# A change to a kernel

A Trainium2 kernel in Tile. Each change is traced through the code before it is run; then its result is given, and at the end why.

## The inputs

From the reference program:

~~~python
D_MODEL = 1024
BATCH = 1
SEQ = 512
DEPTH = 2
N_MIXERS = 2
CHUNK = 64
A_HEADS = 8
A_DK = 128
A_DV = 128
A_CONV = 5
A_W = A_HEADS * A_DK
A_VW = A_HEADS * A_DV
A_CONV_CH = 2 * A_W + A_VW
A_IN = 2 * A_W + 2 * A_VW + 4 * A_HEADS
B_HEADS = 4
B_DK = 128
B_DV = 256
B_RANK = 16
B_TAU = 16.0
B_KW = B_HEADS * B_DK
B_VW = B_HEADS * B_DV
B_IN = 2 * B_KW + 2 * B_VW + 2 * B_RANK
D_FF = 4 * D_MODEL
DEEPNORM_ALPHA = (2 * DEPTH) ** 0.25
DEEPNORM_BETA = (8 * DEPTH) ** -0.25
LN_EPS = 1e-5
RMS_EPS = 1e-6
N_A_LAYERS = (DEPTH + 1) // 2
N_B_LAYERS = DEPTH // 2
kernel_name = "hybrid_gdn_gla_deepnorm_encoder"
F32 = jnp.float32
_drawn_inputs = setup_inputs
def setup_inputs(seed: int = 0) -> dict:
    key = jax.random.key(seed)
    ks = jax.random.split(key, 20)
    nrm = jax.random.normal
    x = nrm(ks[0], (BATCH, SEQ, D_MODEL), F32)
    a_w_in = nrm(ks[1], (N_A_LAYERS, D_MODEL, A_IN), F32) * D_MODEL ** -0.5
    a_conv = nrm(ks[2], (N_A_LAYERS, A_CONV, A_CONV_CH), F32) * A_CONV ** -0.5
    a_alog = jnp.log(jax.random.uniform(ks[3], (N_A_LAYERS, 2, A_HEADS), F32, 1.0, 16.0))
    dt = jnp.exp(jax.random.uniform(ks[4], (N_A_LAYERS, 2, A_HEADS), F32, math.log(1e-3), math.log(1e-1)))
    a_dt_bias = dt + jnp.log(-jnp.expm1(-dt))
    a_norm_g = 1.0 + 0.02 * nrm(ks[5], (N_A_LAYERS, A_DV), F32)
    a_w_out = nrm(ks[6], (N_A_LAYERS, A_VW, D_MODEL), F32) * (A_VW ** -0.5 * DEEPNORM_BETA)
    b_w_in = nrm(ks[7], (N_B_LAYERS, D_MODEL, B_IN), F32) * D_MODEL ** -0.5
    b_gate_w2 = nrm(ks[8], (N_B_LAYERS, 2, B_RANK, B_KW), F32) * B_RANK ** -0.5
    b_gate_b = 0.1 * nrm(ks[9], (N_B_LAYERS, 2, B_KW), F32)
    b_norm_g = 1.0 + 0.02 * nrm(ks[10], (N_B_LAYERS, B_DV), F32)
    b_w_out = nrm(ks[11], (N_B_LAYERS, B_VW, D_MODEL), F32) * (B_VW ** -0.5 * DEEPNORM_BETA)
    ln1_g = 1.0 + 0.02 * nrm(ks[12], (DEPTH, D_MODEL), F32)
    ln1_b = 0.02 * nrm(ks[13], (DEPTH, D_MODEL), F32)
    mlp_w1 = nrm(ks[14], (DEPTH, D_MODEL, D_FF), F32) * D_MODEL ** -0.5
    mlp_w2 = nrm(ks[15], (DEPTH, D_FF, D_MODEL), F32) * (D_FF ** -0.5 * DEEPNORM_BETA)
    ln2_g = 1.0 + 0.02 * nrm(ks[16], (DEPTH, D_MODEL), F32)
    ln2_b = 0.02 * nrm(ks[17], (DEPTH, D_MODEL), F32)
    return {"x": x, "a_w_in": a_w_in, "a_conv": a_conv, "a_alog": a_alog, "a_dt_bias": a_dt_bias,
            "a_norm_g": a_norm_g, "a_w_out": a_w_out, "b_w_in": b_w_in, "b_gate_w2": b_gate_w2,
            "b_gate_b": b_gate_b, "b_norm_g": b_norm_g, "b_w_out": b_w_out, "ln1_g": ln1_g,
            "ln1_b": ln1_b, "mlp_w1": mlp_w1, "mlp_w2": mlp_w2, "ln2_g": ln2_g, "ln2_b": ln2_b}
def setup_inputs(seed=0):
    import zlib
    import numpy as np
    out = dict(_drawn_inputs(seed))
    spreads = {}
    factors = {'a_norm_g': 8.0, 'b_gate_b': 6.308, 'b_norm_g': 8.0}
    for name, (base, spread) in spreads.items():
        noise = np.random.default_rng([zlib.crc32(name.encode()), seed]).standard_normal(out[name].shape)
        drawn = base * np.exp(spread * noise) if base else spread * noise
        out[name] = __import__('jax').numpy.asarray(drawn.astype(out[name].dtype))
    for name, factor in factors.items():
        out[name] = (out[name] * factor).astype(out[name].dtype)
    return out
~~~

## The kernel

This version passes the check below. Parts that the changes do not touch are left out, as marked.

~~~python
import contextlib
import math
import numpy as np
import concourse.bass as bass
from concourse import mybir
from concourse.masks import make_identity
F32 = mybir.dt.float32
F32R = mybir.dt.float32r
BF16 = mybir.dt.bfloat16
F16 = mybir.dt.float16
AF = mybir.ActivationFunctionType
ALU = mybir.AluOpType
AX = mybir.AxisListType
PSUM = bass.MemoryType.PSUM
P = 128
S = 512
D = 1024
KT = D // P
NT = S // P
FF = 4096
ALPHA = 4.0 ** 0.25
LN_EPS = 1e-5
RMS_EPS = 1e-6
class Ctx:
    def __init__(self, tc, nc, pools):
        self.tc, self.nc = tc, nc
        self.const, self.big, self.wst, self.whl, self.small = pools
        nc_ = nc
        self.ident = self.const.tile([P, P], F32, name="ident")
        make_identity(nc_, self.ident[:, :])
        self.xth = self.xtl = self.xt = None
        self.dma_i = 0
        nc.scalar.preload_act_table_set("natural_log_exp_and_others")
    def dma(self, out, in_):
        self.dma_i += 1
        eng = self.nc.sync
        eng.dma_start(out, in_)
    def exp_ln_after(self, ins):
        with self.tc.issue_after(ins.ins):
            self.nc.scalar.preload_act_table_set("natural_log_exp_and_others")
    @contextlib.contextmanager
    def banks(self, **bufs):
        with contextlib.ExitStack() as es:
            self.psum = {tag: es.enter_context(self.tc.tile_pool(name="ps" + tag, bufs=n, space=PSUM))
                         for tag, n in bufs.items()}
            yield
    def bank(self, shape, dt, name, tag):
        return self.psum[tag].tile(list(shape), dt, name=name, tag=tag)
    def split(self, src, shape, pool=None):
        nc = self.nc
        if pool is None:
            hi = self.whl.tile(shape, F32R, name="wh", tag="wh")
            lo = self.whl.tile(shape, F32R, name="wl", tag="wl")
        else:
            hi = pool[0].tile(shape, F32R, name="wxh", tag="wxh", bufs=pool[1])
            lo = pool[0].tile(shape, F32R, name="wxl", tag="wxl", bufs=pool[1])
        nc.scalar.copy(hi, src)
        nc.vector.tensor_tensor(lo, src, hi.bitcast(F32), ALU.subtract)
        return hi, lo
    def wcols(self, w, c0, n=P, pool=None):
        st = self.wst.tile([P, KT, n], F32, name="wst", tag="wst")
        self.dma(st, w[:, c0:c0 + n].rearrange("(k p) n -> p k n", p=P))
        return self.split(st, [P, KT, n], pool)
    def wrows(self, w, r0, c0, pool=None):
        st = self.wst.tile([P, 2, 512], F32, name="wst", tag="wst")
        self.dma(st, w[r0:r0 + 2 * P, c0:c0 + 512].rearrange("(k p) n -> p k n", p=P))
        return self.split(st, [P, 2, 512], pool)
    def mm3(self, ps, ah, al, bh, bl, start, stop):
        mm = self.nc.tensor.matmul
        mm(ps, ah, bh, start=start, stop=False)
        mm(ps, ah, bl, start=False, stop=False)
        mm(ps, al, bh, start=False, stop=stop)
    def proj_cm(self, w, c0, tag, n=P, name="pj"):
        wh, wl = self.wcols(w, c0, n)
        ps = self.bank([P, S], F32, name=name, tag=tag)
        for k in range(KT):
            self.mm3(ps[:n, :], wh[:, k, :], wl[:, k, :], self.xth[:, k, :], self.xtl[:, k, :],
                     k == 0, k == KT - 1)
        return ps
    def proj_halves(self, specs):
        out = [self.bank([P, S], F32, name=name, tag=tag) for _, name, tag in specs]
        for hf in range(2):
            sl = slice(hf * 256, hf * 256 + 256)
            for ps, ((wh, wl), _, _) in zip(out, specs):
                n = wh.shape[-1]
                for k in range(KT):
                    self.mm3(ps[:n, sl], wh[:, k, :], wl[:, k, :], self.xth[:, k, sl], self.xtl[:, k, sl],
                             k == 0, k == KT - 1)
        return out
    def new_x(self):
        self.xth = self.big.tile([P, KT, S], F32R, name="xth", tag="xth")
        self.xtl = self.big.tile([P, KT, S], F32R, name="xtl", tag="xtl")
    def xpose(self, t, src, tags=("tp",)):
        nc = self.nc
        for q in range(2):
            ps = self.bank([P, 4, P], F32, name="tp", tag=tags[(2 * t + q) % len(tags)])
            for i in range(4):
                k = 4 * q + i
                nc.tensor.transpose(ps[:, i, :], src[:, k * P:(k + 1) * P], self.ident)
            hi = self.xth[:, 4 * q:4 * q + 4, t * P:(t + 1) * P]
            lo = self.xtl[:, 4 * q:4 * q + 4, t * P:(t + 1) * P]
            nc.scalar.copy(hi, ps)
            nc.vector.tensor_tensor(lo, ps, hi.bitcast(F32), ALU.subtract)
    def rsqrt(self, out, x, n, scale, eps):
        nc = self.nc
        v = self.small.tile([P, n], F32, name="rsv", tag="rsv")
        y = self.small.tile([P, n], F32, name="rsy", tag="rsy")
        t = self.small.tile([P, n], F32, name="rst", tag="rst")
        nc.vector.tensor_scalar(v, x, scale, eps, ALU.mult, ALU.add)
        nc.scalar.activation(y, v, AF.Ln)
        nc.scalar.activation(y, y, AF.Exp, scale=-0.5)
        nc.vector.tensor_tensor(t, y, y, ALU.mult)
        nc.vector.tensor_tensor(t, t, v, ALU.mult)
        nc.vector.tensor_scalar(t, t, -0.5, 1.5, ALU.mult, ALU.add)
        nc.vector.tensor_tensor(out, y, t, ALU.mult)
    def load_ln(self, g, b, tile):
        out = []
        for i in range(4):
            t = tile(i)
            src = (g, b)[i // 2]
            self.nc.gpsimd.dma_start(t, src[512 * (i % 2):512 * (i % 2) + 512].partition_broadcast(P))
            out.append(t)
        return out
    def layernorm(self, z, out, par, last=False):
        nc = self.nc
        st = self.small.tile([P, 2, 6], F32, name="bst", tag="bst")
        mv = self.small.tile([P, 2], F32, name="bmv", tag="bmv")
        rstd = self.small.tile([P, 1], F32, name="rstd", tag="rstd")
# ... lines 129 to 140 left out
    def new_xt(self):
        self.xt = [self.big.tile([P, D], F32, name=f"xt{t}", tag=f"xt{t}") for t in range(NT)]
    def xh(self, t):
        return [self.xt[t][:, 0:512], self.xt[t][:, 512:1024]]
    def out_part(self, w, ks, lhs, z, tag, hf):
        nc = self.nc
        ws = [self.wrows(w, k * P, hf * 512) for k in ks[::2]]
        for t in range(NT):
            ps = self.bank([P, 512], F32, name="oa", tag=tag)
            sl = slice(t * P, (t + 1) * P)
            for i, k in enumerate(ks):
                ah, al = lhs(k, sl)
                wh, wl = ws[i // 2]
                self.mm3(ps, ah, al, wh[:, i % 2, :], wl[:, i % 2, :], i == 0, i == len(ks) - 1)
            nc.vector.scalar_tensor_tensor(z[t][hf], z[t][hf], ALPHA, ps, ALU.mult, ALU.add)
# ... lines 156 to 171 left out
def mlp(c, w1, w2, g, b, out=None, extra=None):
    tc, nc = c.tc, c.nc
    G = 4
    GF = FF // G // P
    with c.banks(pj=2, ac=4, tp=2), tc.tile_pool(name="mlp", bufs=2) as pool:
        wx = (pool, 5)
        par = c.load_ln(g, b, lambda i: pool.tile([P, 512], F32, name=f"ln{i}", bufs=1))
        def act(ps, ah, al):
            r = pool.tile([P, S], F32, name="r", tag="r")
            nc.scalar.activation(r, ps, AF.Relu)
            nc.vector.tensor_tensor(r, r, r, ALU.mult)
            nc.scalar.copy(ah, r)
            nc.vector.tensor_tensor(al, r, ah.bitcast(F32), ALU.subtract)
        def first(gi):
            ah = pool.tile([P, GF, S], F32R, name="ah", tag="ah")
            al = pool.tile([P, GF, S], F32R, name="al", tag="al")
            f0 = 0
            if gi == 0:
                f0 = 4
                specs = [(c.wcols(w1, f * P, pool=wx if f == 3 else None), "pj", ("pj", "pj", "ac", "ac")[f]) for f in range(f0)]
                for f, ps in enumerate(c.proj_halves(specs)):
                    act(ps, ah[:, f, :], al[:, f, :])
            for f in range(f0, GF):
                act(c.proj_cm(w1, (gi * GF + f) * P, "pj"), ah[:, f, :], al[:, f, :])
            return ah, al
        def evac(gi, t, hf, ps):
            xs = c.xh(t)[hf]
            if gi == 0:
                nc.vector.scalar_tensor_tensor(xs, xs, ALPHA, ps, ALU.mult, ALU.add)
            else:
                nc.vector.tensor_tensor(xs, xs, ps, ALU.add)
        def second(gi, ah, al):
            for hf in range(2):
# ... lines 205 to 215 left out
        def last(gi, ah, al):
            ws = [c.wrows(w2, (gi * GF + 2 * (i % 4)) * P, i // 4 * 512, pool=wx if i >= 3 else None) for i in range(8)]
            if out is None:
                c.new_x()
            for t in range(NT):
# ... lines 221 to 228 left out
                if out is None:
                    c.xpose(t, c.xt[t])
                else:
                    nc.sync.dma_start(out[t * P:(t + 1) * P, :], c.xt[t])
        prev = first(0)
        if extra:
            extra(lambda: pool.tile([P, P], F32, name="tmp", tag="tmp", bufs=2))
# ... lines 236 to 240 left out
def load_x(c, x, tags):
    c.new_xt()
    c.new_x()
    for t in range(NT):
        c.dma(c.xt[t], x[t * P:(t + 1) * P, :])
    for t in range(NT):
        c.xpose(t, c.xt[t], tags)
def sel_masks(c, pool, tmp):
# ... lines 249 to 251 left out
    for w in (1, 2, 4, 8, 16, 32, 64, 128):
        f = tmp().rearrange("p (a b) -> p a b", b=w)
        nc.gpsimd.memset(f, 1.0)
        if w < P:
            nc.gpsimd.affine_select(out=f, in_=f, compare_op=ALU.is_ge, fill=0.0, base=0,
                                    pattern=[[-w, P // w], [0, w]], channel_multiplier=1)
            nc.gpsimd.affine_select(out=f, in_=f, compare_op=ALU.is_ge, fill=0.0, base=w - 1,
                                    pattern=[[w, P // w], [0, w]], channel_multiplier=-1)
        fl = f.rearrange("p a b -> p (a b)")
        if w != 2:
            m = pool.tile([P, P], mybir.dt.uint8, name=f"mu{w}", tag=f"mu{w}", bufs=1)
            if w == 1:
                nc.vector.tensor_copy(m, fl)
            else:
                nc.vector.tensor_tensor(m, fl, prev, ALU.subtract)
            out[w // 2] = m
        prev = fl
    return out
B_H, B_DV = 4, 256
class GlaConst:
    def __init__(self, c, pool, gate_b, norm_g, tmp):
        nc = c.nc
        self.masks = sel_masks(c, pool, tmp)
        self.gb = pool.tile([P, 2, B_H], F32, name="gb", bufs=1)
        nc.gpsimd.dma_start(self.gb, gate_b.rearrange("n (h p) -> p n h", p=P), allow_slow_non_contiguous=True)
        self.ngb = pool.tile([P, 2, B_H], F32, name="ngb", bufs=1)
        nc.gpsimd.tensor_scalar(self.ngb, self.gb, -1.0, None, ALU.mult)
        self.gbc = pool.tile([P, B_DV], F32, name="gbc", bufs=1)
        nc.gpsimd.dma_start(self.gbc, norm_g.partition_broadcast(P))
def gla(c, gc, w_in, gate_w2, w_out, ln_g, ln_b):
    tc, nc = c.tc, c.nc
    H = B_H
    with c.banks(pj=2, ac=4, tp=2), tc.tile_pool(name="gla", bufs=2) as pool:
        oth = pool.tile([P, KT, S], F32R, name="oth", tag="oth", bufs=1)
        otl = pool.tile([P, KT, S], F32R, name="otl", tag="otl", bufs=1)
        gst = c.wst.tile([P, KT, 48], F32, name="gst", tag="wst")
        nc.vector.memset(gst, 0.0)
        base = 2 * H * P + 2 * H * B_DV
        for d in range(2):
            c.dma(gst[:, :, 32 * d:32 * d + 16], w_in[:, base + 16 * d:base + 16 * d + 16].rearrange("(k p) n -> p k n", p=P))
        gwh, gwl = c.split(gst, [P, KT, 48])
        specs = [((gwh, gwl), "gps", "ac")]
        specs += [(c.wcols(w_in, c0), nm, "pj") for c0, nm in ((0, "pjq"), (H * P, "pjk"))]
        gps, *qk0 = c.proj_halves(specs)
        glh = pool.tile([48, S], F32R, name="glh", tag="glh", bufs=1)
        gll = pool.tile([48, S], F32R, name="gll", tag="gll", bufs=1)
        nc.scalar.copy(glh, gps[:48, :])
        nc.vector.tensor_tensor(gll, gps[:48, :], glh.bitcast(F32), ALU.subtract)
        w2f = c.wst.tile([48, S], F32, name="w2f", tag="wst")
        nc.vector.memset(w2f, 0.0)
        for d in range(2):
            c.dma(w2f[32 * d:32 * d + 16, :], gate_w2[d])
        w2h = pool.tile([48, S], F32R, name="w2h", tag="w2h", bufs=1)
        w2l = pool.tile([48, S], F32R, name="w2l", tag="w2l", bufs=1)
        nc.scalar.copy(w2h, w2f)
        nc.vector.tensor_tensor(w2l, w2f, w2h.bitcast(F32), ALU.subtract)
        par = c.load_ln(ln_g, ln_b, lambda i: pool.tile([P, 512], F32, name=f"ln{i}", bufs=1))
        g = (glh, gll, w2h, w2l, gc.gb, gc.ngb, gc.gbc)
# ... lines 310 to 313 left out
        for h in range(H):
            heads[h].mix()
            if h + 1 < H:
                heads[h + 1].project()
            else:
                for hf in range(2):
                    c.out_part(w_out, list(range(2 * h)), lhs, z, "pj", hf)
# ... lines 321 to 323 left out
def gla_vr(c, pool, w_in, c0, name):
    parts = []
    for q in range(2):
        st = c.wst.tile([P, 4, B_DV], F32, name="wst", tag="wst")
# ... lines 328 to 331 left out
        ps = c.bank([P, 2, B_DV], F32, name=name, tag="pj")
# ... lines 333 to 340 left out
class GlaHead:
    def __init__(self, c, pool, h, w_in, gates, masks, oth, otl):
        self.c, self.pool, self.h, self.w_in = c, pool, h, w_in
        self.gates, self.masks, self.oth, self.otl = gates, masks, oth, otl
    def t2(self, name, bufs=2):
        return self.pool.tile([P, S], F32, name=name, tag=name, bufs=bufs)
    def project(self, qk=None):
        c, pool, h, w_in = self.c, self.pool, self.h, self.w_in
        V, A = c.nc.vector, c.nc.scalar
        H = B_H
        glh, gll, w2h, w2l, gb, ngb, gbc = self.gates
        self.A = []
        for d in range(2):
            ps = c.bank([P, S], F32, name="lg", tag="ac")
            rows = slice(32 * d, 32 * d + 16)
            c.mm3(ps, w2h[rows, h * P:(h + 1) * P], w2l[rows, h * P:(h + 1) * P], glh[rows, :], gll[rows, :], True, True)
            e = self.t2("ge", 1)
            A.activation(e, ps, AF.Abs, bias=gb[:, d, h:h + 1])
            A.activation(e, e, AF.Exp, scale=-1.0)
            A.activation(e, e, AF.Ln, bias=1.0)
            r = self.t2("gr", 1)
            A.activation(r, ps, AF.Relu, bias=ngb[:, d, h:h + 1], scale=-1.0)
            V.tensor_tensor(r, r, e, ALU.add)
            a = self.t2(f"a{d}")
            A.activation(a, r, AF.Exp, scale=-1.0 / 16.0)
            self.A.append(a)
        qps = qk[0] if qk else c.proj_cm(w_in, h * P, "pj", name="pjq")
        self.q = self.t2("q")
        A.mul(self.q, qps, float(P) ** -0.5)
        kps = qk[1] if qk else c.proj_cm(w_in, H * P + h * P, "pj", name="pjk")
        self.k = self.t2("k")
        A.copy(self.k, kps)
        self.v = pool.tile([P, NT, B_DV], F32, name="v", tag="v", bufs=2)
        for i, ps in enumerate(gla_vr(c, pool, w_in, 2 * H * P + h * B_DV, "pjv")):
            A.copy(self.v[:, 2 * i:2 * i + 2, :], ps)
        self.sr = sr = pool.tile([P, NT, B_DV], F32, name="sr", tag="sr", bufs=2)
        for i, ps in enumerate(gla_vr(c, pool, w_in, 2 * H * P + H * B_DV + h * B_DV, "pjr")):
            last = A.activation(sr[:, 2 * i:2 * i + 2, :], ps, AF.Silu)
        c.exp_ln_after(last)
        c.nc.gpsimd.tensor_tensor(sr, sr, gbc.unsqueeze(1).to_broadcast([P, NT, B_DV]), ALU.mult)
    def mix(self):
        c, pool, q, k, v = self.c, self.pool, self.q, self.k, self.v
        V, A, T, G = c.nc.vector, c.nc.scalar, c.nc.tensor, c.nc.gpsimd
        t2 = self.t2
        PF, SB = self.A
        SF, PB = t2("SF", 1), t2("PB", 1)
        c.nc.gpsimd.memset(SF, 1.0)
        c.nc.gpsimd.memset(PB, 1.0)
        sc = pool.tile([P, NT, P], F32, name="sc", tag="sc", bufs=1)
        def blk(t, s):
            return t.rearrange("p (b two s) -> p b two s", two=2, s=s)
        def score(kh, qh):
            ps = c.bank([P, NT, P], F32, name="scp", tag="ac")
            for n in range(NT):
                sl = slice(n * P, (n + 1) * P)
                T.matmul(ps[:, n, :], kh[:, sl], qh[:, sl], start=True, stop=True)
            return ps
        def bm(s):
            return self.masks[s].unsqueeze(1).to_broadcast([P, NT, P])
        k2 = t2("kh")
        A.mul(k2, k, 2.0)
        s = 1
        while s < P:
            qh = t2("qh")
            V.tensor_tensor(blk(qh, s)[:, :, 1, :], blk(q, s)[:, :, 1, :], blk(PF, s)[:, :, 1, :], ALU.mult)
            V.tensor_tensor(blk(qh, s)[:, :, 0, :], blk(q, s)[:, :, 0, :], blk(SB, s)[:, :, 0, :], ALU.mult)
            if s > 1:
                kh = t2("kh")
                V.tensor_tensor(blk(kh, s)[:, :, 0, :], blk(k, s)[:, :, 0, :], blk(SF, s)[:, :, 0, :], ALU.mult)
                V.tensor_tensor(blk(kh, s)[:, :, 1, :], blk(k, s)[:, :, 1, :], blk(PB, s)[:, :, 1, :], ALU.mult)
            else:
                kh = k
            ps = score(kh, qh)
            if s == 1:
                A.copy(sc, ps)
                V.copy_predicated(sc, bm(0), score(k2, q))
            else:
                V.copy_predicated(sc, bm(s), ps)
            nb = S // (2 * s)
            def bc(t, half, idx):
                return blk(t, s)[:, :, half, idx:idx + 1].to_broadcast([P, nb, s])
            G.tensor_tensor(blk(SF, s)[:, :, 0, :], blk(SF, s)[:, :, 0, :], bc(PF, 1, s - 1), ALU.mult)
            G.tensor_tensor(blk(PB, s)[:, :, 1, :], blk(PB, s)[:, :, 1, :], bc(SB, 0, 0), ALU.mult)
# ... lines 424 to 426 left out
        def kdec(t, name):
            kd = t2("qh")
            V.tensor_tensor(kd, k, t, ALU.mult)
            ps = c.bank([P, NT, P], F32, name="kdp", tag="ac")
            for n in range(NT):
                T.transpose(ps[:, n, :], kd[:, n * P:(n + 1) * P], c.ident)
            o = pool.tile([P, NT, P], F32, name=name, tag=name, bufs=1)
            A.copy(o, ps)
            return o
        states = []
        for d, (dec, tot) in enumerate(((SF, lambda n: PF[:, n * P + P - 1:n * P + P]), (PB, lambda n: SB[:, n * P:n * P + 1]))):
            kd = kdec(dec, f"kdt{d}")
            st = {}
            order = list(range(NT)) if d == 0 else list(range(NT))[::-1]
            cur = None
            for n, nx in zip(order[:-1], order[1:]):
                ps = c.bank([P, B_DV], F32, name="stp", tag="ac")
                T.matmul(ps, kd[:, n, :], v[:, n, :], start=True, stop=True)
                nw = pool.tile([P, B_DV], F32, name=f"st{d}", tag=f"st{d}", bufs=3)
                if cur is None:
                    A.copy(nw, ps)
                else:
                    V.scalar_tensor_tensor(nw, cur, tot(n), ps, ALU.mult, ALU.add)
                st[nx] = cur = nw
            states.append(st)
        qd = []
        for d, t in enumerate((PF, SB)):
            x = t2("kh")
            V.tensor_tensor(x, q, t, ALU.mult)
            qd.append(x)
        self.ss = c.small.tile([P, NT], F32, name="ss", tag="ss")
        self.ob = []
        for n in range(NT):
            sl = slice(n * P, (n + 1) * P)
            ops = c.bank([P, B_DV], F32, name="op", tag="ac")
            mm = [(sc[:, n, :], v[:, n, :])] + [(qd[d][:, sl], states[d][n]) for d in range(2) if n in states[d]]
            for i, (l, r) in enumerate(mm):
                T.matmul(ops, l, r, start=i == 0, stop=i == len(mm) - 1)
            o = pool.tile([P, B_DV], F32, name="o", tag="o", bufs=4)
            A.copy(o, ops)
            sq = pool.tile([P, B_DV], F32, name="sq", tag="sq", bufs=1)
            A.activation(sq, o, AF.Square, accum_out=self.ss[:, n:n + 1])
            self.ob.append(o)
    def finish(self):
        c, h = self.c, self.h
        V, A, T = c.nc.vector, c.nc.scalar, c.nc.tensor
        rs = c.small.tile([P, NT], F32, name="rs", tag="rs")
        c.rsqrt(rs, self.ss, NT, 1.0 / B_DV, RMS_EPS)
        for n, o in enumerate(self.ob):
            V.scalar_tensor_tensor(o, o, rs[:, n:n + 1], self.sr[:, n, :], ALU.mult, ALU.mult)
        for i in range(2):
            ps = c.bank([P, NT, P], F32, name="otp", tag="tp")
            for n in range(NT):
                T.transpose(ps[:, n, :], self.ob[n][:, i * P:(i + 1) * P], c.ident)
            hi = self.oth[:, 2 * h + i, :].rearrange("p (n t) -> p n t", n=NT)
            lo = self.otl[:, 2 * h + i, :].rearrange("p (n t) -> p n t", n=NT)
            A.copy(hi, ps)
            V.tensor_tensor(lo, ps, hi.bitcast(F32), ALU.subtract)
A_H = 8
NEG = -1e30
class GdnConst:
    def __init__(self, c, pool, w_in, a_log, dt_bias, conv_w, norm_g):
        nc = c.nc
        G, V = nc.gpsimd, nc.vector
        def f32t(name):
            return pool.tile([P, P], F32, name=name, tag="cf", bufs=2)
        def tri(fwd, strict, fill_keep, fill_drop, out):
            t = f32t("tri")
            G.memset(t, fill_keep)
            G.affine_select(out=t, in_=t, compare_op=ALU.is_gt if strict else ALU.is_ge, fill=fill_drop, base=0,
                            pattern=[[1 if fwd else -1, P]], channel_multiplier=-1 if fwd else 1)
            V.tensor_copy(out, t)
        self.cum = [pool.tile([P, P], F32, name=f"cum{d}", bufs=1) for d in range(2)]
        self.mi = [pool.tile([P, P], BF16, name=f"mi{d}", bufs=1) for d in range(2)]
        self.ms = [pool.tile([P, P], BF16, name=f"ms{d}", bufs=1) for d in range(2)]
        for d in range(2):
            tri(d == 0, False, 1.0, 0.0, self.cum[d])
            tri(d == 0, False, 0.0, NEG, self.mi[d])
            tri(d == 0, True, 0.0, NEG, self.ms[d])
        self.ones = pool.tile([P, P], F32, name="ones", bufs=1)
        V.memset(self.ones, 1.0)
        self.idb = pool.tile([P, P], BF16, name="idb", bufs=1)
        V.tensor_copy(self.idb, c.ident)
        self.idh = pool.tile([P, P], F16, name="idh", bufs=1)
        V.tensor_copy(self.idh, c.ident)
        self.same8 = pool.tile([P, P], F16, name="same8", bufs=1)
        self.off = {}
        prev = None
        for w in (8, 16, 32, 64):
            f = f32t("blk")
            G.memset(f, 1.0)
            fv = f.rearrange("p (a b) -> p a b", b=w)
            G.affine_select(out=fv, in_=fv, compare_op=ALU.is_ge, fill=0.0, base=0,
                            pattern=[[-w, P // w], [0, w]], channel_multiplier=1)
            G.affine_select(out=fv, in_=fv, compare_op=ALU.is_ge, fill=0.0, base=w - 1,
                            pattern=[[w, P // w], [0, w]], channel_multiplier=-1)
            if w == 8:
                V.tensor_copy(self.same8, f)
            else:
                m = pool.tile([P, P], F16, name=f"off{w // 2}", bufs=1)
# ... lines 527 to 530 left out
        for s in (8, 16, 32, 64):
            self.pz[s] = pool.tile([P, 2 * NT, P], F16, name=f"pz{s}", bufs=1)
            G.memset(self.pz[s], 0.0)
        ic = f32t("ic")
        V.tensor_reduce(ic[:, :8], c.ident.rearrange("p (b c) -> p c b", c=8), AX.X, ALU.add)
        self.ic = pool.tile([P, 8], F16, name="icc", bufs=1)
        V.tensor_copy(self.ic, ic[:, :8])
        sf = pool.tile([12, 4, P], F32, name="self", tag="E", bufs=2)
        G.memset(sf, 0.0)
        for s in range(3):
            G.affine_select(out=sf, in_=sf, compare_op=ALU.not_equal, fill=1.0, base=-4 * s,
                            pattern=[[-1, 4], [0, P]], channel_multiplier=1)
        self.sel = pool.tile([12, 4, P], BF16, name="sel", bufs=1)
        V.tensor_copy(self.sel, sf)
        cw = pool.tile([120, P], F32, name="cw0", tag="cf", bufs=2)
        nc.scalar.dma_start(cw, conv_w.rearrange("k (t p) -> (k t) p", p=P))
        ps = c.bank([P, P], F32, name="cwp", tag="tp")
        nc.tensor.transpose(ps[:, :120], cw, c.ident[:120, :120])
        self.cw = pool.tile([P, 5, 24], F32, name="cw", bufs=1)
        V.tensor_copy(self.cw, ps[:, :120].rearrange("p (k t) -> p k t", k=5))
        self.ng = pool.tile([P, 1], F32, name="ng", bufs=1)
        nc.scalar.dma_start(self.ng, norm_g.unsqueeze(1), allow_slow_non_contiguous=True)
        M = 4 * A_H
        st = c.wst.tile([P, KT, M], F32, name="bst", tag="wst")
        b0 = 4 * A_H * P
        c.dma(st, w_in[:, b0:b0 + M].rearrange("(k p) n -> p k n", p=P))
        bia = pool.tile([P, 2 * A_H], F32, name="bia", bufs=1)
        coef = pool.tile([P, 2 * A_H], F32, name="coef", bufs=1)
        G.dma_start(bia, dt_bias.rearrange("d h -> (d h)").partition_broadcast(P))
        G.dma_start(coef, a_log.rearrange("d h -> (d h)").partition_broadcast(P))
        nc.scalar.activation(coef, coef, AF.Exp)
        wh, wl = c.split(st, [P, KT, M])
        ps = c.bank([P, S], F32, name="bap", tag="pj")
        for k in range(KT):
            c.mm3(ps[:M, :], wh[:, k, :], wl[:, k, :], c.xth[:, k, :], c.xtl[:, k, :], k == 0, k == KT - 1)
        yr = pool.tile([M, S], F32, name="yr", tag="at", bufs=1)
        nc.scalar.copy(yr, ps[:M, :])
        tps = c.bank([P, NT, P], F32, name="gtp", tag="tp")
        for n in range(NT):
            nc.tensor.transpose(tps[:, n, :M], yr[:, n * P:(n + 1) * P], c.ident[:M, :M])
        def row(name, tag=None, bufs=1):
            return pool.tile([P, NT, M], F32, name=name, tag=tag or name, bufs=bufs)
        def bc(t):
            return t.unsqueeze(1).to_broadcast([P, NT, 2 * A_H])
        y = row("gy")
        V.tensor_scalar(y[:, :, 0:16], tps[:, :, 0:16], -1.0, None, ALU.mult)
        V.tensor_tensor(y[:, :, 16:32], tps[:, :, 16:32], bc(bia), ALU.add)
        e = row("ge", "on", 2)
        nc.scalar.activation(e, y, AF.Abs)
        nc.scalar.activation(e, e, AF.Exp, scale=-1.0)
        dn = row("gd", "on", 2)
        V.tensor_scalar(dn, e, 2.0, None, ALU.add)
        V.reciprocal(dn, dn)
        V.tensor_tensor(e, e, dn, ALU.mult)
        V.tensor_tensor(dn, e, e, ALU.mult)
        pl = row("gl", "E", 2)
        V.tensor_scalar(pl, dn, 2.0 / 17, 2.0 / 15, ALU.mult, ALU.add)
        for n in (13, 11, 9, 7, 5, 3, 1):
            V.tensor_tensor(pl, pl, dn, ALU.mult)
            V.tensor_scalar(pl, pl, 2.0 / n, None, ALU.add)
        V.tensor_tensor(pl, pl, e, ALU.mult)
        V.scalar_tensor_tensor(y, y, 0.0, pl, ALU.max, ALU.add)
        V.tensor_scalar(y, y, -1.0, None, ALU.mult)
        V.tensor_tensor(y[:, :, 16:32], y[:, :, 16:32], bc(coef), ALU.mult)
        self.lnb = y[:, :, 0:16].rearrange("p n (d h) -> p n d h", d=2)
        self.beta = pool.tile([P, NT, 2, 8], F32, name="beta", bufs=1)
        nc.scalar.activation(self.beta, self.lnb, AF.Exp)
        gps = c.bank([P, 4, NT, 8], F32, name="gcp", tag="ac")
        for d in range(2):
            src = y[:, :, 16 + 8 * d:24 + 8 * d]
            nc.tensor.matmul(gps[:, d, :, :], self.cum[d], src, start=True, stop=True)
            nc.tensor.matmul(gps[:, 2 + d, :, :], self.ones, src, start=True, stop=True)
        self.gc = pool.tile([P, NT, 2, 8], F32, name="gc", bufs=1)
        self.tot = pool.tile([P, NT, 2, 8], F32, name="tot", bufs=1)
# ... lines 605 to 607 left out
        self.egl = pool.tile([P, NT, 2, 8], F32, name="egl", bufs=1)
        nc.scalar.activation(self.egl, self.tot, AF.Exp)
def gdn(c, w_in, conv_w, a_log, dt_bias, norm_g, w_out, ln_g, ln_b, x):
    tc, nc = c.tc, c.nc
    with c.banks(pj=2, ac=3, ch=2, tp=1), tc.tile_pool(name="gdn", bufs=1) as pool:
        load_x(c, x, ("ac", "ch", "tp"))
        g = GdnConst(c, pool, w_in, a_log, dt_bias, conv_w, norm_g)
        hi = [c.big.tile([P, 2, S], F32R, name=f"oh{t}", tag=f"xt{t}") for t in range(NT)]
        lo = [pool.tile([P, S], F32R, name="ol", tag="ol", bufs=A_H) for h in range(A_H)]
# ... lines 617 to 619 left out
        def load_z(hf, tiles):
            for t in range(NT):
                z[t][hf] = tiles[t]
                c.dma(tiles[t], x[t * P:(t + 1) * P, 512 * hf:512 * hf + 512])
        def tiles(spec):
            out = []
            for tag, n, two in spec:
                tl = pool.tile([P, 2, S] if two else [P, S], F32, name="z", tag=tag, bufs=n)
                out += [tl[:, 0, :], tl[:, 1, :]] if two else [tl]
            return out
        for i in range(A_H + 2):
            old, mid, new = (heads[j] if 0 <= j < A_H else None for j in (i - 2, i - 1, i))
            if old:
                old.recur()
# ... lines 634 to 639 left out
            if i == A_H:
                load_z(0, tiles((("kq", 3, True), ("sq", 1, True))))
                c.out_part(w_out, list(range(6)), lhs, z, "pj", 0)
            if i == A_H + 1:
                load_z(1, tiles((("kq", 3, True), ("v", 2, False), ("at", 1, False))))
                c.out_part(w_out, list(range(6)), lhs, z, "pj", 1)
                par = c.load_ln(ln_g, ln_b, lambda j: pool.tile([P, S], F32, name="lnp", tag=("ath", "atl", "a8", "o16")[j]))
# ... lines 647 to 651 left out
class GdnHead:
    def __init__(self, c, pool, g, h, w_in, ohi, olo):
        self.c, self.pool, self.g, self.h, self.w_in, self.ohi, self.olo = c, pool, g, h, w_in, ohi, olo
    def t2(self, name, bufs, dt=F32):
        return self.pool.tile([P, NT, P], dt, name=name, tag=name, bufs=bufs)
    def t8(self, name, bufs):
        return self.pool.tile([P, 2 * NT, P], F16, name=name, tag=name, bufs=bufs)
    def bank(self, name, dt=F32, shape=(P, NT, P), tag="ac"):
        return self.c.bank(shape, dt, name, tag)
    def kc(self, n):
        return self.kq[:, 0, n * P:(n + 1) * P]
    def qc(self, n):
        return self.kq[:, 1, n * P:(n + 1) * P]
    def gate(self):
        c = self.c
        zps = c.proj_cm(self.w_in, (3 * A_H + self.h) * P, "pj", name="pjz")
        self.sz = self.pool.tile([P, S], F32, name="sz", tag="sz", bufs=1)
        c.exp_ln_after(c.nc.scalar.activation(self.sz, zps, AF.Silu))
    def project(self, gated):
        c, pool, g, h = self.c, self.pool, self.g, self.h
        V, A, T = c.nc.vector, c.nc.scalar, c.nc.tensor
        self.kq = kq = pool.tile([P, 2, S], F32, name="kq", tag="kq", bufs=3)
        self.v = pool.tile([P, S], F32, name="v", tag="v", bufs=2)
        for i, ci in enumerate((A_H + h, h, 2 * A_H + h)):
            ps = c.proj_cm(self.w_in, ci * P, "pj", name="pj" + "kqv"[i])
            a = kq[:, i, :] if i < 2 else self.v
            A.mul(a, ps, g.cw[:, 2, ci:ci + 1])
            for k in (0, 1, 3, 4):
                d = k - 2
                lo, hi = max(0, -d), S - max(0, d)
                V.scalar_tensor_tensor(a[:, lo:hi], ps[:, lo + d:hi + d], g.cw[:, k, ci:ci + 1], a[:, lo:hi],
                                       ALU.mult, ALU.add)
        A.activation(kq, kq, AF.Silu)
        last = A.activation(self.v, self.v, AF.Silu)
        if gated:
            gated.gate()
        else:
            c.exp_ln_after(last)
        ssp = self.bank("ssp", shape=(P, 2, NT), tag="tp")
        sq = pool.tile([P, 2, S], F32, name="sq", tag="sq", bufs=1)
        A.activation(sq, kq, AF.Square)
        for i in range(2):
            for n in range(NT):
                T.matmul(ssp[:, i, n:n + 1], sq[:, i, n * P:(n + 1) * P], g.ones[:, 0:1], start=True, stop=True)
        lnr = c.small.tile([P, 2, NT], F32, name="lnr", tag="lnr")
        V.tensor_scalar(lnr, ssp, 1e-6, None, ALU.add)
        A.activation(lnr, lnr, AF.Ln)
        V.tensor_scalar(lnr[:, 0, :], lnr[:, 0, :], -0.5, None, ALU.mult)
        V.tensor_scalar(lnr[:, 1, :], lnr[:, 1, :], -0.5, -0.5 * math.log(P), ALU.mult, ALU.add)
        rw = c.small.tile([P, NT, 4], F32, name="rw", tag="rw")
        self.cj = cj = c.small.tile([P, NT, 4], F32, name="cj", tag="cj")
        gc, lnb = g.gc[:, :, :, h], g.lnb[:, :, :, h]
        rk = lnr[:, 0, :].unsqueeze(2).to_broadcast([P, NT, 2])
        rq = lnr[:, 1, :].unsqueeze(2).to_broadcast([P, NT, 2])
        V.tensor_tensor(rw[:, :, 0:2], gc, rk, ALU.add)
        V.tensor_tensor(rw[:, :, 2:4], gc, rq, ALU.add)
        V.tensor_tensor(cj[:, :, 0:2], rk, gc, ALU.subtract)
        V.tensor_tensor(cj[:, :, 2:4], cj[:, :, 0:2], lnb, ALU.add)
        neg = c.small.tile([P, NT, 2], F32, name="neg", tag="neg")
        A.activation(neg, rw[:, :, 0:2], AF.Exp)
        V.tensor_scalar(neg, neg, -1.0, None, ALU.mult)
        kds = c.small.tile([P, NT, 2], F32, name="kds", tag="kds")
        V.tensor_tensor(kds, cj[:, :, 0:2], g.tot[:, :, :, h], ALU.add)
        A.activation(kds, kds, AF.Exp)
        V.tensor_tensor(kds, kds, g.beta[:, :, :, h], ALU.mult)
        self.neg, self.kds = neg, kds
        rs = c.small.tile([P, NT, 12], BF16, name="rsp", tag="rsp")
        r1 = c.small.tile([P, NT, 4], F32, name="r1", tag="r1")
        V.tensor_copy(rs[:, :, 0:4], rw)
        V.tensor_tensor(r1, rw, rs[:, :, 0:4], ALU.subtract)
        V.tensor_copy(rs[:, :, 4:8], r1)
        V.tensor_tensor(r1, r1, rs[:, :, 4:8], ALU.subtract)
        V.tensor_copy(rs[:, :, 8:12], r1)
        rtp = self.bank("rtp", BF16, tag="tp")
        for n in range(NT):
            T.transpose(rtp[:12, n, :], rs[:, n, :], g.idb)
        self.rt = pool.tile([12, S], BF16, name="rt", tag="rt", bufs=2)
        A.copy(self.rt, rtp[:12, :, :].rearrange("p n i -> p (n i)"))
    def expo(self, ri, cj, mask):
        T, A, g = self.c.nc.tensor, self.c.nc.scalar, self.g
        ps = self.bank("ep")
        T.matmul(ps, g.sel[:, ri, :], self.rt, start=True, stop=False)
        T.matmul(ps, g.idb, mask.unsqueeze(1).to_broadcast([P, NT, P]), start=False, stop=True)
        e = self.t2("E", 2)
        for n in range(NT):
            A.activation(e[:, n, :], ps[:, n, :], AF.Exp, bias=self.cj[:, n, cj:cj + 1])
        return e
    def solve(self):
        c, pool, g, h = self.c, self.pool, self.g, self.h
        V, A, T, G = c.nc.vector, c.nc.scalar, c.nc.tensor, c.nc.gpsimd
        U = 2 * NT
        t8 = self.t8
        ath, atl = t8("ath", 1), t8("atl", 1)
        kk = self.bank("kk")
        for n in range(NT):
            T.matmul(kk[:, n, :], self.kc(n), self.kc(n), start=True, stop=True)
        for d in range(2):
            e = self.expo(d, 2 + d, g.ms[d])
            at = self.t2("at", 1)
            V.tensor_tensor(at, kk, e, ALU.mult)
            us = slice(d * NT, (d + 1) * NT)
            A.copy(ath[:, us, :], at)
            G.tensor_tensor(atl[:, us, :], at, ath[:, us, :], ALU.subtract)
        def masked(m, name, eng):
            t = t8(name, 1)
            eng.tensor_tensor(t, ath, m.unsqueeze(1).to_broadcast([P, U, P]), ALU.mult)
            return t
        a8 = masked(g.same8, "a8", V)
        aoff = {s: masked(g.off[s], f"o{s}", G) for s in (8, 16, 32)}
        aoff[64] = ath
        icb = g.ic.unsqueeze(1).to_broadcast([P, U, 8])
        dc = None
        for it in range(7):
            ps = self.bank("hp", shape=(P, U, 8))
            for u in range(U):
                T.matmul(ps[:, u, :], a8[:, u, :], g.ic if dc is None else dc[:, u, :], start=True, stop=True)
            nd = pool.tile([P, U, 8], F16, name="dc", tag="dc", bufs=2)
            V.tensor_tensor(nd, icb, ps, ALU.subtract)
            dc = nd
        dd = t8("Dd", 1)
        V.tensor_tensor(dd.rearrange("p u (b c) -> p u b c", c=8),
                        dc.unsqueeze(2).to_broadcast([P, U, 16, 8]),
                        g.same8.rearrange("p (b c) -> p b c", c=8).unsqueeze(1).to_broadcast([P, U, 16, 8]), ALU.mult)
        xp = self.bank("xp", F16, (P, U, P))
        for u in range(U):
# ... lines 777 to 779 left out
        def half(t, s, i):
            return t.rearrange("p u (b two s) -> p u b two s", two=2, s=s)[:, :, :, i, :]
        def prod(lhs, rhs, s, i):
            for d in range(2):
                us = slice(d * NT, (d + 1) * NT)
                ps = self.bank("lv", shape=(P, NT, 64 // s, s))
                r = half(rhs[:, us, :], s, i ^ d)
                for n in range(NT):
                    T.matmul(ps[:, n, :, :], lhs[:, d * NT + n, :], r[:, n], start=True, stop=True)
                yield us, i ^ d, ps
        for s in (8, 16, 32):
# ... lines 791 to 799 left out
        pd = g.pz[64]
        row = lambda i: slice(64 * i, 64 * i + 64)
        for us, i, ps in prod(ath, dd, 64, 0):
            A.mul(pd[row(1 - i), us, row(i)], ps[row(1 - i), :, 0, :], -1.0)
        od = list(prod(xd, pd, 64, 0))
        ox = list(prod(pd, xd, 64, 1))
        for us, i, ps in od:
            V.tensor_copy(dd[row(1 - i), us, row(i)], ps[row(1 - i), :, 0, :])
        for us, i, ps in ox:
            A.copy(xd[row(1 - i), us, row(i)], ps[row(1 - i), :, 0, :])
        rr = t8("a8", 1)
        V.tensor_tensor(rr, g.idh.unsqueeze(1).to_broadcast([P, U, P]), dd, ALU.subtract)
        for d in range(2):
            us = slice(d * NT, (d + 1) * NT)
            ps = self.bank("nw")
            for n in range(NT):
                u = d * NT + n
                T.matmul(ps[:, n, :], ath[:, u, :], dd[:, u, :], start=True, stop=False)
                T.matmul(ps[:, n, :], atl[:, u, :], dd[:, u, :], start=False, stop=True)
            V.tensor_tensor(rr[:, us, :], rr[:, us, :], ps, ALU.subtract)
        self.xf = pool.tile([P, U, P], F32, name="xf", tag="xf", bufs=2)
        for d in range(2):
            us = slice(d * NT, (d + 1) * NT)
            ps = self.bank("nw")
            for n in range(NT):
                u = d * NT + n
                T.matmul(ps[:, n, :], rr[:, u, :], xd[:, u, :], start=True, stop=True)
            V.tensor_tensor(self.xf[:, us, :], xd[:, us, :], ps, ALU.add)
        qk = self.bank("qk")
        for n in range(NT):
            T.matmul(qk[:, n, :], self.kc(n), self.qc(n), start=True, stop=True)
        self.qke, self.qd = [], []
        for d in range(2):
            ps = self.bank("ep")
            T.matmul(ps, g.sel[:, 2 + d, :], self.rt, start=True, stop=True)
            e = self.t2("E", 2)
            A.activation(e, ps, AF.Exp)
            t = self.t2("qd", 2)
            V.tensor_tensor(t, self.kq[:, 1, :].rearrange("p (n i) -> p n i", n=NT), e, ALU.mult)
            self.qd.append(t)
            e = self.expo(2 + d, d, g.mi[d])
            t = self.t2("qke", 2)
            V.tensor_tensor(t, qk, e, ALU.mult)
            self.qke.append(t)
        out = []
        for src, nm in ((self.kq[:, 0, :], "kt"), (self.v, "vt")):
            ps = self.bank("ktp", tag="tp")
            for n in range(NT):
                T.transpose(ps[:, n, :], src[:, n * P:(n + 1) * P], c.ident)
            t = self.t2(nm, 2)
            A.copy(t, ps)
            out.append(t)
        self.kt, self.vt = out
    def recur(self):
        c, pool, g, h = self.c, self.pool, self.g, self.h
        V, A, T = c.nc.vector, c.nc.scalar, c.nc.tensor
        states, vns = [{}, {}], [{}, {}]
        cur = [None, None]
        for step in range(NT):
            for d in range(2):
                n = step if d == 0 else NT - 1 - step
                if cur[d] is None:
                    r = self.vt[:, n, :]
                else:
                    m1 = self.bank("m1", shape=(P, P), tag="ch")
                    T.matmul(m1, self.kc(n), cur[d], start=True, stop=True)
                    r = pool.tile([P, P], F32, name="r", tag="r", bufs=3)
                    V.scalar_tensor_tensor(r, m1, self.neg[:, n, d:d + 1], self.vt[:, n, :], ALU.mult, ALU.add)
                m2 = self.bank("m2", shape=(P, P), tag="ch")
                T.matmul(m2, self.xf[:, d * NT + n, :], r, start=True, stop=True)
                states[d][n] = cur[d]
                if step < NT - 1:
                    vd = pool.tile([P, P], F32, name="vd", tag="vd", bufs=3)
                    A.mul(vd, m2, self.kds[:, n, d:d + 1])
                vn = pool.tile([P, P], F32, name="vn", tag="vn", bufs=9)
                A.mul(vn, m2, g.beta[:, n, d, h:h + 1])
                vns[d][n] = vn
                if step < NT - 1:
                    m3 = self.bank("m3", shape=(P, P), tag="ch")
                    T.matmul(m3, self.kt[:, n, :], vd, start=True, stop=True)
                    sn = pool.tile([P, P], F32, name="sn", tag="sn", bufs=12)
                    if cur[d] is None:
                        V.tensor_copy(sn, m3)
                    else:
                        V.scalar_tensor_tensor(sn, cur[d], g.egl[:, n, d, h:h + 1], m3, ALU.mult, ALU.add)
                    cur[d] = sn
        self.op = op = self.bank("op", tag="ch")
        for n in range(NT):
            mm = [(self.qke[d][:, n, :], vns[d][n]) for d in range(2)]
            mm += [(self.qd[d][:, n, :], states[d][n]) for d in range(2) if states[d][n] is not None]
            for i, (l, r) in enumerate(mm):
                T.matmul(op[:, n, :], l, r, start=i == 0, stop=i == len(mm) - 1)
    def finish(self):
        c, pool, g, op = self.c, self.pool, self.g, self.op
        V, A, T = c.nc.vector, c.nc.scalar, c.nc.tensor
        sq = pool.tile([P, NT, P], F32, name="osq", tag="on", bufs=2)
        A.activation(sq, op, AF.Square)
        ss = c.small.tile([P, NT], F32, name="oss", tag="ss")
        V.tensor_reduce(ss, sq, AX.X, ALU.add)
        rs_ = c.small.tile([P, NT], F32, name="ors", tag="rs")
        c.rsqrt(rs_, ss, NT, 1.0 / P, RMS_EPS)
        on = self.t2("on", 2)
        V.tensor_tensor(on, op, rs_.unsqueeze(2).to_broadcast([P, NT, P]), ALU.mult)
        otp = self.bank("otp", tag="ch")
        for n in range(NT):
            T.transpose(otp[:, n, :], on[:, n, :], c.ident)
        p = pool.tile([P, S], F32, name="p", tag="on", bufs=2)
# ... lines 907 to 909 left out
_INS = ["x", "a_w_in", "a_conv", "a_alog", "a_dt_bias", "a_norm_g", "a_w_out", "b_w_in", "b_gate_w2",
        "b_gate_b", "b_norm_g", "b_w_out", "ln1_g", "ln1_b", "mlp_w1", "mlp_w2", "ln2_g", "ln2_b"]
def body(tc, nc, a, out):
    with contextlib.ExitStack() as es:
        def pool(name, bufs, **kw):
            return es.enter_context(tc.tile_pool(name=name, bufs=bufs, **kw))
# ... lines 916 to 919 left out
        with tc.tile_pool(name="gcst", bufs=1) as gp:
# ... lines 921 to 925 left out
def kernel(**inputs):
    import concourse.bacc as bacc
    import concourse.tile as tile
    from concourse.bass_utils import run_bass_kernel_spmd
    nc = bacc.Bacc("TRN2", target_bir_lowering=False, num_devices=1)
    arrays, aps = {}, {}
    for name in _INS:
        v = np.ascontiguousarray(inputs[name])
        arrays[f"in_{name}"] = v
        aps[name] = nc.dram_tensor(f"in_{name}", v.shape, mybir.dt.from_np(v.dtype), kind="ExternalInput").ap()
    out = nc.dram_tensor("out_0", (1, S, D), F32, kind="ExternalOutput").ap()
# ... lines 937 to 941 left out
~~~

## The check

Each version is built for the chip and then run in the instruction-level simulator with its race detector on. The run must end, and the outputs must be finite and agree with the reference within bounds. A version can fail by a data race, a semaphore race, a deadlock, NaN or inf, wrong values, a read of memory that it has not written, or a refusal by the build. The simulator fills memory that was never written with NaN and refuses most reads of bytes that still belong to an earlier tile. Tile gives a tile its slot at its first write; tiles of one tag take their slots in the order in which the code first writes them, while other ready work may be reordered; a deadlock over slots is found when the kernel is built.

## Change 1, to the kernel above

~~~diff
--- before.py
+++ after.py
@@ -483,26 +483,17 @@
             A.copy(hi, ps)
             V.tensor_tensor(lo, ps, hi.bitcast(F32), ALU.subtract)
 A_H = 8
-NEG = -1e30
 class GdnConst:
     def __init__(self, c, pool, w_in, a_log, dt_bias, conv_w, norm_g):
         nc = c.nc
         G, V = nc.gpsimd, nc.vector
         def f32t(name):
             return pool.tile([P, P], F32, name=name, tag="cf", bufs=2)
-        def tri(fwd, strict, fill_keep, fill_drop, out):
-            t = f32t("tri")
-            G.memset(t, fill_keep)
-            G.affine_select(out=t, in_=t, compare_op=ALU.is_gt if strict else ALU.is_ge, fill=fill_drop, base=0,
-                            pattern=[[1 if fwd else -1, P]], channel_multiplier=-1 if fwd else 1)
-            V.tensor_copy(out, t)
         self.cum = [pool.tile([P, P], F32, name=f"cum{d}", bufs=1) for d in range(2)]
-        self.mi = [pool.tile([P, P], BF16, name=f"mi{d}", bufs=1) for d in range(2)]
-        self.ms = [pool.tile([P, P], BF16, name=f"ms{d}", bufs=1) for d in range(2)]
-        for d in range(2):
-            tri(d == 0, False, 1.0, 0.0, self.cum[d])
-            tri(d == 0, False, 0.0, NEG, self.mi[d])
-            tri(d == 0, True, 0.0, NEG, self.ms[d])
+        for d, t in enumerate(self.cum):
+            G.memset(t, 1.0)
+            G.affine_select(out=t, in_=t, compare_op=ALU.is_ge, fill=0.0, base=0,
+                            pattern=[[1 - 2 * d, P]], channel_multiplier=2 * d - 1)
         self.ones = pool.tile([P, P], F32, name="ones", bufs=1)
         V.memset(self.ones, 1.0)
         self.idb = pool.tile([P, P], BF16, name="idb", bufs=1)
@@ -727,15 +718,18 @@
             T.transpose(rtp[:12, n, :], rs[:, n, :], g.idb)
         self.rt = pool.tile([12, S], BF16, name="rt", tag="rt", bufs=2)
         A.copy(self.rt, rtp[:12, :, :].rearrange("p n i -> p (n i)"))
-    def expo(self, ri, cj, mask):
-        T, A, g = self.c.nc.tensor, self.c.nc.scalar, self.g
-        ps = self.bank("ep")
-        T.matmul(ps, g.sel[:, ri, :], self.rt, start=True, stop=False)
-        T.matmul(ps, g.idb, mask.unsqueeze(1).to_broadcast([P, NT, P]), start=False, stop=True)
+    def expo(self, ps, d, cj, strict):
+        A, G = self.c.nc.scalar, self.c.nc.gpsimd
         e = self.t2("E", 2)
         for n in range(NT):
             A.activation(e[:, n, :], ps[:, n, :], AF.Exp, bias=self.cj[:, n, cj:cj + 1])
+        G.affine_select(out=e, in_=e, compare_op=ALU.is_gt if strict else ALU.is_ge, fill=0.0, base=0,
+                        pattern=[[0, NT], [1 - 2 * d, P]], channel_multiplier=2 * d - 1)
         return e
+    def row(self, ri):
+        ps = self.bank("ep")
+        self.c.nc.tensor.matmul(ps, self.g.sel[:, ri, :], self.rt, start=True, stop=True)
+        return ps
     def solve(self):
         c, pool, g, h = self.c, self.pool, self.g, self.h
         V, A, T, G = c.nc.vector, c.nc.scalar, c.nc.tensor, c.nc.gpsimd
@@ -746,7 +740,7 @@
         for n in range(NT):
             T.matmul(kk[:, n, :], self.kc(n), self.kc(n), start=True, stop=True)
         for d in range(2):
-            e = self.expo(d, 2 + d, g.ms[d])
+            e = self.expo(self.row(d), d, 2 + d, True)
             at = self.t2("at", 1)
             V.tensor_tensor(at, kk, e, ALU.mult)
             us = slice(d * NT, (d + 1) * NT)
@@ -830,14 +824,13 @@
             T.matmul(qk[:, n, :], self.kc(n), self.qc(n), start=True, stop=True)
         self.qke, self.qd = [], []
         for d in range(2):
-            ps = self.bank("ep")
-            T.matmul(ps, g.sel[:, 2 + d, :], self.rt, start=True, stop=True)
+            ps = self.row(2 + d)
             e = self.t2("E", 2)
             A.activation(e, ps, AF.Exp)
             t = self.t2("qd", 2)
             V.tensor_tensor(t, self.kq[:, 1, :].rearrange("p (n i) -> p n i", n=NT), e, ALU.mult)
             self.qd.append(t)
-            e = self.expo(2 + d, d, g.mi[d])
+            e = self.expo(ps, d, d, False)
             t = self.t2("qke", 2)
             V.tensor_tensor(t, qk, e, ALU.mult)
             self.qke.append(t)
~~~

### Trace

1. The hunks in order.
   - `NEG`, `tri`, `self.mi` and `self.ms` go. `self.cum[d]` is filled in place by `G.memset` and `G.affine_select`. Tag `cf` loses six tiles.
   - `expo(ps, d, cj, strict)` now takes a PSUM tile, runs four Exp activations into tag `E`, then runs a GpSimd select over `e`.
   - `row(ri)` takes an `ac` bank `ep` and does one matmul.
   - The first loop of `solve` calls `self.expo(self.row(d), d, 2 + d, True)`.
   - The second loop makes one `ep` bank for both the unmasked Exp and `expo(ps, d, d, False)`.

2. The `cum` values. The old call for d=0 was `tri(True, False, 1.0, 0.0, ...)`: step 1 along the free axis, channel multiplier -1, `is_ge`. The new line has `1 - 2 * 0 = 1` and `2 * 0 - 1 = -1`, so j - p >= 0 keeps 1.0. For d=1 the step is -1 and the multiplier 1, so p - j >= 0 keeps 1.0, as the old `fwd=False` did. Each `cum{d}` is a separate [128,128] F32 tile with `bufs=1`, written whole by the memset. GpSimd writes and reads SBUF here. Each Q7 core works on its own 16 partitions, and the select reads and writes the same partitions. This closes.

3. Are any removed names still read? In the printed code, `g.ms` and `g.mi` were read only in the two changed `expo` calls, and `NEG` only in `tri`. `self.idb` is still written and is read by `T.transpose(rtp[:12, n, :], rs[:, n, :], g.idb)`. The left-out lines of `__init__` and `solve` cannot be checked for those names. The new method `row` is reached as `self.row`. The later `row = lambda i: slice(...)` in `solve` is a local name and does not hide the attribute, while the `row` in `GdnConst.__init__` is local there.

4. The select's geometry. `e` is [128, 4, 128], and the pattern `[[0, NT], [1 - 2 * d, P]]` has counts 4 and 128, which match the free dimensions.
   - d=0, strict: block n=0, p=5, j=5 gives 0, and `is_gt` drops it. j=6 gives 1 and is kept.
   - Middle block n=2, p=64: j=65 is kept and j=64 dropped, with step 0 over n.
   - Last block n=3, p=127: nothing is kept.
   - d=1, strict: p - j > 0 keeps j below p.
   - Non-strict keeps the diagonal.

   These are the regions where the old masks held 0.0 rather than `NEG`. The fill 0.0 equals Exp of about -1e30, so the values after the select agree with the old ones.

5. Operands and engines. The select touches `e` only, which is F32 in SBUF. GpSimd never sees `ps`, so the rule that it cannot reach PSUM is kept. The four activations write `e[:, 0..3, :]`, so all bytes are written before the select. The reader `V.tensor_tensor(at, kk, e, ALU.mult)` or `V.tensor_tensor(t, qk, e, ALU.mult)` follows the select in code. ScalarE to GpSimd to VectorE is a tracked write, read-write and read of one tile, so semaphores are generated for both crossings.

6. Accumulation flags in PSUM. The old `ep` group was `start=True, stop=False` followed by the mask matmul. The new one is a single matmul with `start=True, stop=True` over [128, 4, 128] F32, which is 2048 bytes: one bank. The operands `g.sel[:, ri, :]` ([12, 128]) and `self.rt` ([12, 512]) are both BF16. The row is written whole and no partial group remains. This closes.

7. Can slots cycle? `ac` has 3 banks. In the first loop `kk` holds one. `ep` for d=0 is released after four Exps, and `ep` for d=1 takes another. In the second loop `qk` holds one and `ps` one. `ps` is read by `A.activation(e, ps, AF.Exp)` and then by the four biased Exps. Before those Exps, `e` needs an `E` slot. There are two: the first `e` waits only on the product into `qd`, and the second takes the other slot. For d=1 the third `e` waits for the first `e` to be read by the `qd` product, which needs `self.kq` and a `qd` slot and nothing from the later `ps`. There is no cycle.

8. What do the four Exps write before the select? In the old code the exponent in the dropped triangle carried -1e30, so Exp gave 0. Now the full exponent is evaluated there. The row carries gc_i plus a normalisation term, and the bias `cj` carries minus gc_j. `gc` comes from the matmul of `cum` with y[16:32], that is -exp(a_log) * softplus(projection + dt_bias), summed over a 128-token block. All steps are at most 0. In the kept triangle the difference is at most 0. In the dropped triangle it is positive and as large as the decay summed across the block.

9. How large is that? `a_w_in` is scaled by D_MODEL ** -0.5, so the projection is about N(0,1). softplus of that plus the bias averages about 1.65 times dt for small dt. exp(a_log) is uniform on 1 to 16 and dt is log-uniform on 1e-3 to 1e-1. For A=12 and dt=0.08 the mean step is about 1.5, and 127 steps give about 190. For A=8 and dt=0.02 it is about 33. F32 Exp overflows above about 88.7. Overflow needs A * dt above about 0.42. That holds for roughly 14% of the draws. There are 2 * 8 = 16 draws, so at least one overflows with a chance of about 0.9. The log-norm terms of q and k shift this by only a few units.

10. Does something bound it first? The bias is added inside the activation, and no `min` or clamp stands between `ps` and Exp. For d=0, p=127, j=0 the argument is gc_0 - gc_127, the full positive sum. The symmetric d=1 case is p=0, j=127. So `e` holds +inf at dropped positions for a strongly decaying head, until the select.

11. Does the inf reach a product? `affine_select` substitutes the fill rather than multiplying by a 0/1 mask, so inf * 0 is not formed by its meaning. `at` and `qke` would come out finite. But the inf has been written to SBUF by an activation and is read by the GpSimd select as an input. The check names NaN or inf as a failure, and an intermediate inf is a value on the way. Whether the simulator inspects each operand for finiteness is not shown by the code, and the Trainium skill does not say. The old additive mask kept every operand finite.

12. Weighing. Geometry, flags, slots, engine legality and ordering all close on the printed lines. The riskiest new access is the select's read of `e` after an unmasked Exp. If only outputs are examined, the fill closes it. If operands are examined, the first strongly decaying head fails inside `solve`, in the first loop. That numeric hazard is likely for these inputs and is the only fault found, so the forecast is an inf met on the way, with a substantial chance of passing.

Verdict before the run: it produces NaN or inf (chance of passing: 39 in 100).

### Result

The version produced NaN or inf.

~~~text
NonfiniteError: dt.float32@ep_4493_set:[[512, 128], [1, 128]]_acted has 446 nonfinite elements, 2.72216796875%
~~~

## Trying a fix

Steps 8 to 10 found it: the unmasked Exp in `expo` overflows in the dropped triangle. The message's `ep_4493` with `_acted` is one [128, 128] block of that Exp: 446 of 16384 elements, 2.722%. The select must precede Exp, at both calls.

~~~diff
--- before.py
+++ after.py
@@ -720,10 +720,10 @@
         A.copy(self.rt, rtp[:12, :, :].rearrange("p n i -> p (n i)"))
     def expo(self, ps, d, cj, strict):
-        A, G = self.c.nc.scalar, self.c.nc.gpsimd
+        V, A, G = self.c.nc.vector, self.c.nc.scalar, self.c.nc.gpsimd
         e = self.t2("E", 2)
-        for n in range(NT):
-            A.activation(e[:, n, :], ps[:, n, :], AF.Exp, bias=self.cj[:, n, cj:cj + 1])
-        G.affine_select(out=e, in_=e, compare_op=ALU.is_gt if strict else ALU.is_ge, fill=0.0, base=0,
+        V.tensor_tensor(e, ps, self.cj[:, :, cj:cj + 1].to_broadcast([P, NT, P]), ALU.add)
+        G.affine_select(out=e, in_=e, compare_op=ALU.is_gt if strict else ALU.is_ge, fill=-1e30, base=0,
                         pattern=[[0, NT], [1 - 2 * d, P]], channel_multiplier=2 * d - 1)
+        A.activation(e, e, AF.Exp)
         return e
     def row(self, ri):
~~~

The sum of row and column terms is finite, the select puts -1e30 over every dropped position, and Exp then meets only kept exponents or gives 0. The add has one PSUM input and `cj` in SBUF; GpSimd still sees only `e`. No tile or bank is added, so slots stay as traced. The remaining risk is a second fault hidden behind the inf, such as the broadcast of `cj` or the two-dimensional select; both have printed precedents of the same form. Chance of passing: 91 in 100.

The patched version passed the check.

The run confirms the fix: the select now sets the dropped exponents before the Exp, so the overflow is gone at both calls of `expo`, not merely hidden. The patched version was not run on a chip. The mask tiles and mask matmul stay removed. Given up is the bias fused into the four activations, now a VectorE add. The unmasked `A.activation(e, ps, AF.Exp)` needs no mend: its decay term is at most 0. The try's "must" is too strict: any bound on the exponent ahead of the Exp that leaves the kept entries unchanged, with the select after it, would also stop the overflow.

## Why change 1 failed

The rule is that, for this check, an F32 Exp must have an argument below its overflow point, about 88.7, at every position it evaluates, dropped positions included; a large negative argument only gives 0. That an intermediate counts comes from the message. Before the change, the mask matmul added `NEG` in PSUM ahead of the Exp, so dropped entries became 0.

On a chip, the select by its meaning replaces the infs, so the output might survive. That was not run.

The trace in hindsight. Steps 8 to 10 decided it, and they hold. The arithmetic recounts: 88.7 / (127 * 1.65) is about 0.42, the chance that A * dt exceeds it is about 0.14, and 1 - 0.86^16 is about 0.91. Step 11 left open whether an intermediate is inspected. The result settles that it is, at the activation, before the select reads it. Step 12's "in the first loop" is not settled, since both loops use an `ep` bank. Step 12 also put the danger at the select's read of `e`; the message names the result of the Exp itself. Step 3 rested partly on left-out lines for other uses of the removed names; the patched version, which still lacks those names, passed. Step 9 rests on an estimate over the draws, and the result bears it out. The select's geometry in step 4 also serves the patched version, with -1e30 as the fill. No second fault showed.

To carry over. When a mask moves from before an Exp to after it, bound the exponent in the masked-out region with the real input ranges: a later select can repair the value but not the overflow that the check sees at the activation.
